# A change to a kernel

A Trainium2 kernel in raw Bass. Each change is traced through the code before it is run; then its result is given, and at the end why.

## The inputs

From the reference program:

~~~python
D_MODEL = 2048
BATCH = 1
SEQ = 256
DEPTH = 2
DEC_BATCH = 8
DEC_SEQ = 8
PAST_LEN = 2048
PAGE_SIZE = 128
N_MIXERS = 2
N_DELTA_LAYERS = (DEPTH + 1) // N_MIXERS
N_POOL_LAYERS = DEPTH // N_MIXERS
EXPAND = 2
D_INNER = EXPAND * D_MODEL
HEAD_DIM = 128
N_QK_HEADS = D_MODEL // HEAD_DIM
N_V_HEADS = D_INNER // HEAD_DIM
QK_DIM = N_QK_HEADS * HEAD_DIM
CONV_WIDTH = 4
CONV_DIM = 2 * QK_DIM + D_INNER
DELTA_IN_DIM = CONV_DIM + D_INNER + 2 * N_V_HEADS
CHUNK = 64
POOL_WINDOWS = (2, 4, 8, 16)
N_POOL_GROUPS = len(POOL_WINDOWS)
POOL_GROUP_DIM = D_INNER // N_POOL_GROUPS
POOL_BUF = max(POOL_WINDOWS) - 1
NORM_EPS = 1e-6
kernel_name = 'hybrid_gated_delta_pool_decoder_step'
_drawn_inputs = setup_inputs
def setup_inputs(seed: int = 0) -> dict:
    key = jax.random.key(seed)
    ks = jax.random.split(key, 20)
    f32 = jnp.float32
    nd, npl = N_DELTA_LAYERS, N_POOL_LAYERS
    dt = jnp.exp(jax.random.uniform(ks[7], (nd, N_V_HEADS), f32, np.log(1e-3), np.log(1e-1)))
    return {
        'x_prompt': jax.random.normal(ks[0], (BATCH, SEQ, D_MODEL), f32),
        'x_sample': jax.random.normal(ks[1], (DEC_BATCH, DEC_SEQ, D_MODEL), f32),
        'state_delta': 0.1 * jax.random.normal(ks[2], (nd, DEC_BATCH, N_V_HEADS, HEAD_DIM, HEAD_DIM), f32),
        'cache_conv': jax.random.normal(ks[3], (nd, DEC_BATCH, CONV_WIDTH - 1, CONV_DIM), f32),
        'cache_pool': jax.random.normal(ks[4], (npl, DEC_BATCH, POOL_BUF, D_INNER), f32),
        'norm_w': 1.0 + 0.02 * jax.random.normal(ks[5], (DEPTH, D_MODEL), f32),
        'final_norm_w': 1.0 + 0.02 * jax.random.normal(ks[6], (D_MODEL,), f32),
        'delta_w_in': jax.random.normal(ks[8], (nd, D_MODEL, DELTA_IN_DIM), f32) * D_MODEL ** -0.5,
        'delta_conv_w': jax.random.normal(ks[9], (nd, CONV_WIDTH, CONV_DIM), f32) * CONV_WIDTH ** -0.5,
        'delta_a_log': jnp.log(jax.random.uniform(ks[10], (nd, N_V_HEADS), f32, 1.0, 16.0)),
        'delta_dt_bias': dt + jnp.log(-jnp.expm1(-dt)),
        'delta_o_norm_w': 1.0 + 0.02 * jax.random.normal(ks[11], (nd, HEAD_DIM), f32),
        'delta_w_out': jax.random.normal(ks[12], (nd, D_INNER, D_MODEL), f32) * D_INNER ** -0.5,
        'pool_w_in': jax.random.normal(ks[13], (npl, D_MODEL, 2 * D_INNER), f32) * D_MODEL ** -0.5,
        'pool_w_group': jax.random.normal(ks[14], (npl, N_POOL_GROUPS, POOL_GROUP_DIM, POOL_GROUP_DIM), f32) * POOL_GROUP_DIM ** -0.5,
        'pool_scale': 1.0 + 0.02 * jax.random.normal(ks[15], (npl, D_INNER), f32),
        'pool_w_out': jax.random.normal(ks[16], (npl, D_INNER, D_MODEL), f32) * D_INNER ** -0.5,
    }
def setup_inputs(seed=0):
    import zlib
    import numpy as np
    out = dict(_drawn_inputs(seed))
    spreads = {}
    factors = {'final_norm_w': 2.789, 'delta_o_norm_w': 4.822, 'pool_scale': 6.801}
    for name, (base, spread) in spreads.items():
        noise = np.random.default_rng([zlib.crc32(name.encode()), seed]).standard_normal(out[name].shape)
        drawn = base * np.exp(spread * noise) if base else spread * noise
        out[name] = __import__('jax').numpy.asarray(drawn.astype(out[name].dtype))
    for name, factor in factors.items():
        out[name] = (out[name] * factor).astype(out[name].dtype)
    return out
~~~

## The kernel

This version passes the check below. Parts that the changes do not touch are left out, as marked.

~~~python
import concourse.bass as bass
from concourse import mybir
P = 128
NPT, NSEQ, SLEN = 256, 8, 8
T = NPT + NSEQ * SLEN
DM, DI = 2048, 4096
KT = DM // P
NH = DM // P
QKV = 2 * DM + DI
TAPS = 4
SW = SLEN + TAPS - 1
S_AT = NPT + TAPS - 1
CW = S_AT + NSEQ * SW
CV = CW - (TAPS - 1)
# ... lines 15 to 17 left out
PSW = SLEN + PB
PS_AT = PB + NPT
PW = PS_AT + NSEQ * PSW
# ... lines 21 to 23 left out
BL = 32
# ... lines 25 to 36 left out
J_OUT_B = J_POOL + 12 * NG
V_SCALE, V_O = 3 * KT, 5 * KT
GC, NBETA, HBETA, NBE, EGC, DEC = (5 * k for k in range(6))
EGL = 30
EGC_SWAP, NBE_ODD = 50, 52
def build(nc, x_prompt, x_sample, state_delta, cache_conv, cache_pool, norm_w, final_norm_w, delta_w_in,
          delta_conv_w, delta_a_log, delta_dt_bias, delta_o_norm_w, delta_w_out, pool_w_in, pool_w_group,
          pool_scale, pool_w_out, y_prompt, y_sample, new_sd_p, new_cc_p, new_cp_p, new_sd_s, new_cc_s, new_cp_s):
    def place(at, name, shape, dt=F32):
        size = 1 if dt == U8 else 4
        for n in shape:
            size *= n
        t = nc.alloc_sbuf_tensor_at(name, [P] + list(shape), dt, offset=at[0])
        at[0] += (size + 31) // 32 * 32
        return t
    m = [(nc.sbuf_base + 31) // 32 * 32]
    y = list(m)
    xhi = place(m, "xhi", [KT, T], F32R)
    xlo = place(m, "xlo", [KT, T], F32R)
    wraw = place(m, "wraw", [4, PK * 256])
    whi = place(m, "whi", [4, PK * 256], F32R)
    wlo = place(m, "wlo", [4, PK * 256], F32R)
    branch = place(m, "branch", [2 * KT, T])
    ident = place(m, "ident", [P])
    ones = place(m, "ones", [P])
    mask_p = place(m, "mask_p", [P])
    mask_s = place(m, "mask_s", [P])
    level = place(m, "level", [TILE_LEVELS, BL], U8)
    seqmask = place(m, "seqmask", [NSEQ])
    minushalf = place(m, "minushalf", [8])
    vecs = place(m, "vecs", [96])
    convw = place(m, "convw", [NH, 4, TAPS])
    table = place(m, "table", [NH, 53])
    small = place(m, "small", [64])
# ... lines 71 to 82 stand in the diff
    nb = place(a, "nb", [11])
    hb = place(a, "hb", [5])
    vb = place(a, "vb", [5, P])
    dec = place(a, "dec", [5, P])
    e = list(a)
    lmat = place(a, "lmat", [5, P])
    uc = list(a)
    yc = place(a, "yc", [5, BL])
    xc = place(a, "xc", [5, BL])
    p5 = place(a, "p5", [4, BL])
    udm = place(uc, "udm", [4, P])
    a[0] = max(a[0], uc[0])
    amat = place(a, "amat", [5, P])
    a_t = place(a, "a_t", [5, P])
    dec_t = place(a, "dec_t", [5, P])
    hide_p = place(a, "hide_p", [P])
    hide_s = place(a, "hide_s", [P])
    s_s = place(a, "s_s", [NSEQ, 2, P])
    s_p = place(a, "s_p", [2, P])
    up = list(a)
    ud = place(a, "ud", [2, P])
    p6 = place(up, "p6", [4, 64])
    u_m = place(a, "u_m", [3, P])
    dmask = place(a, "dmask", [4])
    o_m = amat
    cur = place(a, "cur", [53])
    cwcur = place(a, "cwcur", [4, TAPS])
    gc_next = place(a, "gc_next", [5])
    ngc = place(a, "ngc", [5])
    kept = a[0]
    kq_m = place(a, "kq_m", [2 * P + 64])
    dec_in = place(a, "dec_in", [5, P])
    n16 = place(a, "n16", [2 * 136])
# ... lines 116 to 145 left out
    gsb = place(e, "gsb", [NSEQ, 32])
# ... lines 147 to 171 left out
    ps = nc.alloc_psum_tensor("ps", [P, 8, 512], F32)
    D0, D1, D2, D3 = (ps[:, n, :] for n in (4, 5, 6, 7))
# ... lines 174 to 182 left out
    def strip_blocks(t, h):
        at = h * (BL * P + BL)
        return t.rearrange("(u y) -> u y", u=5)[:, at:at + BL * P].rearrange("u (s w) -> s u w", w=P)[:, :, 0:BL]
    sems = {}
    def E(name):
        if name not in sems:
            sems[name] = nc.alloc_semaphore(name)
        return sems[name]
# ... lines 191 to 198 left out
    def blocks(v, n):
        return v.rearrange("p (u c) -> p u c", u=n)
    def wide(v, n):
        return v.rearrange("p (u o) -> p u o", o=1).to_broadcast([P, n, P])
    def wide_row(v, n):
        return v[:].rearrange("p (o c) -> p o c", o=1).to_broadcast([P, n, P])
# ... lines 205 to 207 left out
    def sample_cols(n0, n1):
        return silu[:, n0:n1, NPT:CV].rearrange("p n (b s) -> p n b s", s=SW)[:, :, :, TAPS - 1:]
    def toks(v):
        return v.rearrange("p n (b s) -> p n b s", s=SLEN)
    def k_blocks(half):
        at = half * P
        return kq_m[:, at:at + 160].rearrange("p (b c) -> p b c", c=40)[:, :, 0:SLEN]
    def q_blocks(half):
        at = half * P + SLEN
        return kq_m[:, at:at + 160].rearrange("p (t c) -> p t c", c=80)[:, :, 0:48].rearrange(
            "p t (x d) -> p t x d", d=24)[:, :, :, 0:SLEN]
    def swapped(v, x):
        return v.rearrange("p u (t x s) -> p u t x s", x=2, s=SLEN)[:, :, :, x, :]
# ... lines 221 to 249 left out
    def k_tile(slot, k_w, hi, lo, k_x, pair, first, last, halves=(0, 1)):
# ... lines 251 to 269 left out
    sq_tok = convout[:].rearrange("p n c -> p (n c)")
    def delta_sp(sp):
# ... lines 272 to 350 left out
            if j == 10:
                strips_back(1)
            if j == 6:
                sp.wait_ge(E("diff"), 1)
                sp.wait_ge(E("hidden"), 1)
                decays(1)
            head_piece(1, HEADS + 12, j)
        with sp.Fori(2, NH) as i:
            sp.wait_ge(E("cc_t"), i)
            cache_rows(i)
            for j in range(12):
                if j == 2:
                    sp.wait_ge(E("diff"), i)
                    sp.wait_ge(E("hidden"), i)
                    decays(i)
                if j == 4:
                    cache_store(i - 1)
                if j == 5:
                    states_out(i - 2)
                if j == 9:
                    sp.wait_ge(E("m_in"), i * 16)
                    sp.wait_ge(E("delta_out"), i * 48 - 32)
                    states_in(i - 1)
                if j == 10:
                    strips_back(i)
                head_piece(i, i * 12 + HEADS, j)
        early = ht[:, 0:EARLY, :].rearrange("p k t -> p (k t)")
        for j in range(12 + PK):
            if j == 4:
                cache_store(NH - 1)
            if j == 5:
                states_out(NH - 2)
            if j == 9:
# ... lines 384 to 393 stand in the diff
            load(sp, OUT_A + j, j % 4, one_block(j % 4, w_out, PK * (j % 4), 256 * (j // 4)))
        sp.wait_ge(E("cc_dma"), 128 * NH)
        sp.wait_ge(E("ksqs1"), NH)
        sp.dma_start(ht[:, EARLY:KT, :].rearrange("p k t -> p (k t)"), ht_dram[:, EARLY * T:KT * T]
                     ).then_inc(E("ht_in"), 16)
        states_out(NH - 1)
    def delta_pool(pool):
        gp = nc.gpsimd
        for t in (ident, mask_p, tri_p, blk_s):
            gp.memset(t[:], 0.0 if t in (ident, mask_p) else 1.0).then_inc(E("consts"), 1)
        gp.memset(ones[:], 1.0).then_inc(E("consts"), 1)
        gp.memset(minushalf[:], -0.5).then_inc(E("consts"), 1)
        gp.memset(lv[:], 1.0).then_inc(E("consts"), 1)
        gp.memset(seqmask[:], 1.0).then_inc(E("consts"), 1)
        pool.wait_ge(E("consts"), 8)
        def keep_where(out, in_, base, pattern, cm, fill, op=ALU.is_ge):
            return gp.affine_select(out=out, in_=in_, compare_op=op, fill=fill, base=base, pattern=pattern,
                                    channel_multiplier=cm)
        NB = P // SLEN
        keep_where(ident[:], ident[:], 0, [[-1, P]], 1, 1.0, ALU.not_equal).then_inc(E("ident"), 1)
        pool.wait_ge(E("ident"), 1)
        gp.memset(xtok[64:P, 2, :], 0.0).then_inc(E("ident"), 1)
        pool.wait_ge(E("ident"), 2)
        keep_where(tri_p[:], tri_p[:], 0, [[1, P]], -1, 0.0).then_inc(E("consts"), 1)
        keep_where(blk_s[:], blk_s[:], 0, [[-SLEN, NB], [0, SLEN]], 1, 0.0).then_inc(E("consts"), 1)
        keep_where(mask_p[:], mask_p[:], 0, [[-1, P]], 1, NEG).then_inc(E("consts"), 1)
        pool.wait_ge(E("consts"), 11)
        keep_where(mask_s[:], mask_p[:], SLEN - 1, [[SLEN, NB], [0, SLEN]], -1, NEG).then_inc(E("consts"), 1)
        keep_where(tri_s[:], tri_p[:], 0, [[-SLEN, NB], [0, SLEN]], 1, 0.0).then_inc(E("consts"), 1)
        keep_where(blk_s[:], blk_s[:], SLEN - 1, [[SLEN, NB], [0, SLEN]], -1, 0.0).then_inc(E("consts"), 1)
        pool.wait_ge(E("ident"), 1)
        for h in range(2):
            gp.tensor_copy(shift[:, 64 * h:64 * h + 64], ident[:, 64:P]).then_inc(E("consts"), 1)
        pool.wait_ge(E("consts"), 16)
        for step, (base, pattern, cm) in enumerate(((0, [[-SLEN, NSEQ]], 1), (SLEN - 1, [[SLEN, NSEQ]], -1))):
# ... lines 429 to 433 left out
        for x in range(2):
            gp.tensor_copy(swapped(tri_w[:].rearrange("p (o c) -> p o c", o=1), 1 - x),
                           swapped(tri_s[:].rearrange("p (o c) -> p o c", o=1), x)).then_inc(E("parity"), 1)
# ... lines 437 to 469 left out
        for h in range(4):
            r = slice(BL * h, BL * h + BL)
            unit = ident[r, BL * h:BL * h + BL].rearrange("p (o c) -> p o c", o=1)
            gp.tensor_copy(pc[r, :, :], unit.to_broadcast([BL, 5, BL])).then_inc(E("consts"), 1)
            pool.wait_ge(E("consts"), 66 + h)
        def decay_hidden(i):
            pool.wait_ge(E("hide"), 3)
            pool.wait_ge(E("dec_landed"), i * 16 + 16)
            if not isinstance(i, int) or i:
                pool.wait_ge(E("at"), i)
            gp.tensor_tensor(dec_t[:, 0:4, :], dec_in[:, 0:4, :], wide_row(hide_p, 4), ALU.add)
            gp.tensor_tensor(dec_t[:, 4, :], dec_in[:, 4, :], hide_s[:], ALU.add).then_inc(E("hidden"), 1)
# ... lines 482 to 487 left out
        keep_where(hide_s[:], hide_p[:], 0, [[-SLEN, NB], [0, SLEN]], 1, -NEG).then_inc(E("hide"), 1)
# ... lines 489 to 492 left out
        def delta(n, next_hidden):
# ... lines 494 to 498 left out
            gp.tensor_tensor(hb[:, 0:4].rearrange("p (v c) -> p v c", v=2), cur[:, HBETA:HBETA + 4].rearrange("p (v c) -> p v c", v=2),
                             small[:, 11:13].rearrange("p (o c) -> p o c", o=1).to_broadcast([P, 2, 2]), ALU.mult)
# ... lines 501 to 503 left out
            gp.tensor_tensor(dmask[:], dmask[:], cur[:, DEC + 4:DEC + 5].to_broadcast([P, 4]), ALU.mult).then_inc(E("d_mask"), 1)
# ... lines 505 to 507 left out
            gp.tensor_tensor(small[:, 16:20].rearrange("p (v c) -> p v c", v=2),
                             small[:, 8:10].rearrange("p (o c) -> p o c", o=1).to_broadcast([P, 2, 2]),
                             cur[:, EGC:EGC + 4].rearrange("p (v c) -> p v c", v=2), ALU.mult)
            gp.tensor_tensor(small[:, 30:32], small[:, 10:11].to_broadcast([P, 2]), cur[:, EGC_SWAP:EGC_SWAP + 2], ALU.mult
# ... lines 512 to 520 left out
    def delta_act(act):
# ... lines 522 to 577 left out
        def cc_evac(i, bank):
            if loop_of(i):
                act.wait_ge(E("conv"), i * 16)
            act.wait_ge(E("cc_t"), i + 1)
            sc.activation(conv_strips(convin, 0, 4, 0, TAPS - 1),
                          blocks(bank[:, 384:512], 4)[:, :, 0:24].rearrange("p n (b r) -> p n b r", b=NSEQ), ACT.Copy
                          ).then_inc(E("cc_evac"), 1)
        def cc_tail(i):
# ... lines 586 to 589 left out
            sc.activation(tail[:, :, 0:24].rearrange("p n (b r) -> p n b r", b=NSEQ),
                          conv_strips(convin, 0, 4, SLEN, TAPS - 1), ACT.Copy)
            sc.activation(tail[:, :, 24:27], convin[:, :, NPT:NPT + 3], ACT.Copy).then_inc(E("tail"), 1)
        def cc_store(i):
# ... lines 594 to 596 left out
            sc.activation(cc_out[:], D3[:, 0:P], ACT.Copy).then_inc(E("cc_out"), 1)
# ... lines 598 to 600 left out
        def decays_turned(n):
            act.wait_ge(E("cur"), n)
            act.wait_ge(E("hidden"), n)
            for u in range(5):
                last = sc.activation(dec_t[:, u, :], dec_t[:, u, :], ACT.Exp, scale=-1.0, bias=ngc[:, u:u + 1])
            last.then_inc(E("dec_t"), 1)
        def silus(i, between=None):
            if loop_of(i):
                act.wait_ge(E("ksqs1"), i)
            act.wait_ge(E("conv"), i * 16 + 16)
            sc.activation(silu[:, 0:2, :], convout[:, 0:2, :], ACT.Tanh, scale=0.5).then_inc(E("tanh"), 1)
            sc.activation(silu[:, 2:4, :], convout[:, 2:4, :], ACT.Tanh, scale=0.5).then_inc(E("tanh"), 1)
            if between:
                between()
            act.wait_ge(E("silu"), i + 1)
            sc.activation(samp[:, 1, :].rearrange("p (o b s) -> p o b s", o=2, b=NSEQ),
                          sample_cols(1, 2).to_broadcast([P, 2, NSEQ, SLEN]), ACT.Copy)
            sc.activation(samp[:, 0, 0:64].rearrange("p (b s) -> p b s", b=NSEQ), sample_cols(0, 1)[:, 0], ACT.Copy)
            for x in range(2):
                sc.activation(swapped(samp[:, 3, :].rearrange("p (v c) -> p v c", v=2), 1 - x),
                              sample_cols(0, 1).rearrange("p o (t x) s -> p o t x s", x=2)[:, :, :, x, :].to_broadcast(
                                  [P, 2, NSEQ // 2, SLEN]), ACT.Copy)
            sc.activation(samp[:, 2, :].rearrange("p (o b s) -> p o b s", o=2, b=NSEQ), sample_cols(2, 4), ACT.Copy
# ... lines 624 to 627 left out
        def delta(n, split, cached, store, next_silus, tail_next, behind_squares=None, last=False):
# ... lines 629 to 638 left out
            done.then_inc(E("squares"), 1)
# ... lines 640 to 643 left out
            done.then_inc(E("squares"), 1)
            act.wait_ge(E("z_evac"), n)
            sc.activation(gate[:], zraw[:], ACT.Tanh, scale=0.5).then_inc(E("z_tanh"), 1)
# ... lines 647 to 649 left out
            for half in range(2):
                sc.activation(k_blocks(half), samp[:, 1, 32 * half:32 * half + 32].rearrange("p (b s) -> p b s", s=SLEN),
                              ACT.Copy)
                done = sc.activation(q_blocks(half), samp[:, 0, 32 * half:32 * half + 32].rearrange(
                    "p (t x s) -> p t x s", x=2, s=SLEN), ACT.Copy)
# ... lines 655 to 683 left out
            for k in range(LEVEL_16, TILE_LEVELS + 1):
                if k == TILE_LEVELS:
                    act.wait_ge(E("lp5"), n)
                    sc.activation(p5[:], blocks(D0[:, 0:P], 4), ACT.Copy).then_inc(E("p5"), 1)
# ... lines 688 to 691 left out
                else:
                    for h in (64, 0):
                        done = sc.activation(ym[h:h + BL, 0:4, h + BL:h + 64], blocks(D1[h:h + BL, 0:P], 4), ACT.Copy)
# ... lines 695 to 698 left out
            for s in range(2):
                done = sc.activation(p6[0:64, 2 * s:2 * s + 2, :], blocks(D0[64 * s:64 * s + 64, 0:P], 2), ACT.Copy)
# ... lines 701 to 703 left out
            for s in range(2):
                done = sc.activation(ym[0:64, 2 * s:2 * s + 2, 64:P], blocks(D1[64 * s:64 * s + 64, 0:P], 2), ACT.Copy)
# ... lines 706 to 708 left out
            sc.activation(u_m[:], blocks(D1[:, 0:384], 3), ACT.Copy).then_inc(E("u_sb"), 1)
# ... lines 710 to 716 left out
            sc.activation(s_p[:], blocks(D0[:, 0:256], 2), ACT.Copy).then_inc(E("s0"), 1)
# ... lines 718 to 720 left out
            sc.activation(u_m[:, 0:2, :], blocks(D2[:, 0:256], 2), ACT.Copy).then_inc(E("u_sb"), 1)
# ... lines 722 to 765 left out
    def delta_dve(dve):
# ... lines 767 to 815 left out
        v.tensor_copy(rb[:], D3[:, 0:T]).then_inc(E("rms_row"), 1)
# ... lines 817 to 821 left out
        gates = blocks(D0[:, 0:3 * P], 3)[:, :, 64:P]
        v.tensor_copy(graw[:, 0:2, :], gates[:, 0:2, :])
        v.tensor_copy(gtail[:], gates[:, 2, :]).then_inc(E("g_in"), 1)
        def evacuate(at, i, used, name):
# ... lines 826 to 829 left out
            v.tensor_tensor(convin[:, at:at + 2, TAPS - 1:S_AT], ps[:, at:at + 2, 0:NPT],
                            rb[:, 0:NPT].rearrange("p (o c) -> p o c", o=1).to_broadcast([P, 2, NPT]), ALU.mult)
            for q in range(at, at + 2):
                last = v.tensor_tensor(conv_strips(convin, q, q + 1, TAPS - 1, SLEN)[:, 0],
                                       ps[:, q, NPT:T].rearrange("p (b s) -> p b s", s=SLEN),
                                       rb[:, NPT:T].rearrange("p (b s) -> p b s", s=SLEN), ALU.mult)
# ... lines 836 to 840 left out
        def z_evac(i):
            dve.wait_ge(E("z_half"), i + 1)
            if not isinstance(i, int) or i > 0:
                dve.wait_ge(E("gate"), i)
            v.tensor_tensor(zraw[:, 0, :], ps[:, 0, 0:T], rb[:], ALU.mult).then_inc(E("z_low"), 1)
            dve.wait_ge(E("w_used"), i * 12 + (HEADS + 12))
            v.tensor_tensor(zraw[:, 1, :], ps[:, 1, 0:T], rb[:], ALU.mult).then_inc(E("z_evac"), 1)
# ... lines 848 to 852 left out
        def conv(i, half, j):
# ... lines 854 to 859 left out
            for q in range(2 * half, 2 * half + 2):
                if j == 0:
                    ins = v.tensor_scalar(convout[:, q, :], convin[:, q, 0:CV], cwcur[:, q, 0:1], None, ALU.mult)
                else:
                    dve.wait_ge(E("conv"), done + (2 * (j - 1) + q % 2 + 1))
                    ins = v.scalar_tensor_tensor(convout[:, q, :], convin[:, q, j:j + CV], cwcur[:, q, j:j + 1],
                                                 convout[:, q, :], ALU.mult, ALU.add)
                ins.then_inc(E("conv"), 1)
# ... lines 868 to 881 left out
        v.tensor_tensor(gy[:], graw[:, :, 32:64], gvec[:, 1:2, :].to_broadcast([P, 3, 32]), ALU.add).then_inc(E("g_in"), 1)
# ... lines 883 to 886 left out
        v.scalar_tensor_tensor(gg[:], gg[:], -1.0, gvec[:, 0:1, :].to_broadcast([P, 3, 32]), ALU.mult, ALU.mult
# ... lines 888 to 890 left out
        v.tensor_tensor(gsb[0:64, :, :], gg[0:64, 2:3, :].to_broadcast([64, NSEQ, 32]),
                        seqmask[0:64, :].rearrange("p (b o) -> p b o", o=1).to_broadcast([64, NSEQ, 32]), ALU.mult
# ... lines 893 to 899 left out
        for j in range(2):
            conv(0, 0, j)
        split_lo(dve, HEADS + 9, 1)
        dve.wait_ge(E("g_pe"), 3)
        gc3, gl3 = blocks(D2[:, 0:96], 3), blocks(D2[:, 96:192], 3)
# ... lines 905 to 909 left out
        for q in range(2):
            r = slice(64 * q, 64 * q + 64)
            for x in range(2):
                v.tensor_scalar(table[r, :, EGC_SWAP + x], D2[r, 192:224].rearrange("p (h v) -> p h v", v=2)[:, :, q],
# ... lines 914 to 916 left out
        v.tensor_copy(table[:, :, EGL + 4:EGL + 20].rearrange("p h (b v) -> p h b v", v=2),
                      D3[:, 0:256].rearrange("p (b h v) -> p h b v", b=NSEQ, v=2))
# ... lines 919 to 921 left out
        v.tensor_scalar(blocks(gct[:], NH), table[:, :, GC:GC + 5], -1.0, None, ALU.mult).then_inc(E("g_vec"), 1)
        for j in range(2, TAPS):
            conv(0, 0, j)
# ... lines 925 to 929 left out
        for x, at in enumerate((NBE + 4, NBE_ODD)):
            last = v.scalar_tensor_tensor(table[:, :, at], table[:, :, NBETA + 4], parity[:, x:x + 1], table[:, :, EGC + 4],
# ... lines 932 to 946 left out
        def silus(i):
            dve.wait_ge(E("tanh"), i * 2 + 1)
            v.scalar_tensor_tensor(silu[:, 0:2, :], silu[:, 0:2, :], 1.0, convout[:, 0:2, :], ALU.add, ALU.mult)
            dve.wait_ge(E("tanh"), i * 2 + 2)
            v.scalar_tensor_tensor(silu[:, 2:4, :], silu[:, 2:4, :], 1.0, convout[:, 2:4, :], ALU.add, ALU.mult
                                   ).then_inc(E("silu"), 1)
        def delta(n, d, split, conv_next, weights_next, decays_next, silus_next, qk_next, v_next, z_next, early_low=None,
                  low=None):
            split(0)
            if not low:
# ... lines 957 to 964 left out
            dve.wait_ge(E("squares"), n * 2 - 1)
            v.tensor_scalar(small[:, 3:6], small[:, 57:60], 4 * EPS, None, ALU.add).then_inc(E("sums"), 1)
            v.tensor_copy(k_tok[:], blocks(D1[:, 0:384], 3)).then_inc(E("k_tok"), 1)
            dve.wait_ge(E("sums"), n * 2 - 1)
            v.reciprocal(small[:, 21:24], small[:, 3:6]).then_inc(E("r2"), 1)
            dve.wait_ge(E("r2"), n)
            betas = cur[:, NBETA:NBETA + 20].rearrange("p (t c) -> p t c", t=2)
            scaled = nb[:, 0:10].rearrange("p (t c) -> p t c", t=2)
            for half in range(2):
                v.tensor_tensor(scaled[:, :, 2 * half:2 * half + 2], betas[:, :, 2 * half:2 * half + 2],
                                small[:, 21:23].rearrange("p (o c) -> p o c", o=1).to_broadcast([P, 2, 2]), ALU.mult)
            v.tensor_scalar(scaled[:, :, 4], betas[:, :, 4], small[:, 23:24], None, ALU.mult).then_inc(E("nb"), 1)
            dve.wait_ge(E("kk_ps"), n)
            dve.wait_ge(E("dec"), n)
            dve.wait_ge(E("nb"), n)
            for u in range(5):
                kk = D2[:, 256 * (u % 2) + P:256 * (u % 2) + 256]
                if u < 4:
                    v.scalar_tensor_tensor(lmat[:, u, :], kk, nb[:, u:u + 1], dec[:, u, :], ALU.mult, ALU.mult)
                else:
                    v.scalar_tensor_tensor(blocks(lmat[:, u, :], 2),
                                           D3[:, 64:P].rearrange("p (o c) -> p o c", o=1).to_broadcast([P, 2, 64]),
                                           nb[:, u:u + 1], blocks(dec[:, u, :], 2), ALU.mult, ALU.mult).then_inc(E("l_mat"), 1)
            v.tensor_scalar(nb[:, 10:11], cur[:, NBE_ODD:NBE_ODD + 1], small[:, 23:24], None, ALU.mult).then_inc(E("nb_odd"), 1)
            if low:
                low(2)
            dve.wait_ge(E("qkv_ps"), n * 3 - 1)
            dve.wait_ge(E("hb"), n)
            v.tensor_tensor(vb[:, 0:4, :], blocks(D0, 4), wide(hb[:, 0:4], 4), ALU.mult)
            v.tensor_scalar(vb[:, 4, :], D3[:, 384:512], hb[:, 4:5], None, ALU.mult)
            dve.wait_ge(E("squares"), n * 2)
            v.tensor_scalar(small[:, 0:3], small[:, 54:57], float(P), 4 * P * EPS, ALU.mult, ALU.add).then_inc(E("sums"), 1)
            if low:
# ... lines 998 to 1013 stand in the diff
            for m in range(1, 7):
                if m > 1:
                    dve.wait_ge(E("x16"), n * 17 - 18 + 2 * m)
                prod = t16[0:40, 0:2 * (7 - m) * m].rearrange("p (d r c) -> p d r c", d=2, c=m)
                v.tensor_tensor(prod, x8[:, :, m + 1:8, m:m + 1].to_broadcast([40, 2, 7 - m, m]),
                                x8[:, :, m:m + 1, 0:m].to_broadcast([40, 2, 7 - m, m]), ALU.mult).then_inc(E("x16"), 1)
                if m == 1:
                    v.tensor_copy(n16[0:40, 0:256:17], ones[0:40, 0:16]).then_inc(E("x16"), 1)
                dve.wait_ge(E("x16"), n * 17 - 17 + 2 * m)
                v.tensor_tensor(x8[:, :, m + 1:8, 0:m], x8[:, :, m + 1:8, 0:m], prod, ALU.add).then_inc(E("x16"), 1)
            x16 = n16[0:40, 0:256].rearrange("p (r c) -> p r c", c=16)
            terms = t16[0:40, :].rearrange("p (r c k) -> p r c k", c=8, k=8)
            half = h16[0:40, :].rearrange("p (r c) -> p r c", c=8)
            low = x16[:, 8:16, 0:8]
            def rows_by_columns(left, right):
                v.tensor_tensor(terms, left.rearrange("p r (o k) -> p r o k", o=1).to_broadcast([40, 8, 8, 8]),
                                right.rearrange("p k (o c) -> p o c k", o=1).to_broadcast([40, 8, 8, 8]), ALU.mult
                                ).then_inc(E("x16"), 1)
            dve.wait_ge(E("x16"), n * 17 - 4)
            rows_by_columns(low, x16[:, 0:8, 0:8])
            dve.wait_ge(E("x16"), n * 17 - 3)
            v.tensor_reduce(half, terms, mybir.AxisListType.X, ALU.add).then_inc(E("x16"), 1)
            dve.wait_ge(E("x16"), n * 17 - 2)
            rows_by_columns(x16[:, 8:16, 8:16], half)
# ... lines 1038 to 1043 stand in the diff
            split(5)
            dve.wait_ge(E("x_in"), n * 64)
            v.transpose(yc[:], xc[:]).then_inc(E("y3"), 1)
            conv_next(0, 2)
            conv_next(0, 3)
            split(6)
            for k in range(LEVEL_16, TILE_LEVELS + 1):
                units = 4
                if k < TILE_LEVELS:
                    dve.wait_ge(E("c_all"), 1)
                    dve.wait_ge(E(f"lp{k}"), n)
                    v.copy_predicated(half_blocks(pc[:, 0:units, :], k, 1),
                                      level[:, k:k + 1, 0:16].rearrange("p o (j b) -> p o j b", b=1 << k).to_broadcast(
                                          [P, units, 16 >> k, 1 << k]), packed(D0, units, k)).then_inc(E(f"p{k}"), 1)
                else:
                    dve.wait_ge(E("x4"), n)
                    v.tensor_copy(xm[0:BL, :, 0:BL], xc[0:BL, 0:4, :])
                    v.tensor_copy(xm[BL:64, :, BL:64], xc[BL:64, 0:4, :])
                if k < TILE_LEVELS:
                    split(3 + k)
                if k == 4:
                    dve.wait_ge(E("ksqs_ps"), n)
                    dve.wait_ge(E("rqe"), n)
                    dve.wait_ge(E("nb_odd"), n)
                    v.scalar_tensor_tensor(vb[:, 4, :], D3[:, 256:384], nb[:, 9:10], vb[:, 4, :], ALU.mult, ALU.add
                                           ).then_inc(E("r4"), 1)
                    v.tensor_scalar(o_m[:, 4, :], D3[:, 256:384], small[:, 30:31], None, ALU.mult).then_inc(E("o4"), 1)
                    dve.wait_ge(E("r4"), 2 * n - 1)
                    v.scalar_tensor_tensor(vb[:, 4, :], D3[:, 384:512], nb[:, 10:11], vb[:, 4, :], ALU.mult, ALU.add
                                           ).then_inc(E("r4"), 1)
                    dve.wait_ge(E("o4"), 2 * n - 1)
                    v.scalar_tensor_tensor(o_m[:, 4, :], D3[:, 384:512], small[:, 31:32], o_m[:, 4, :], ALU.mult, ALU.add
                                           ).then_inc(E("o4"), 1)
                if k < TILE_LEVELS:
# ... lines 1078 to 1083 left out
                else:
                    dve.wait_ge(E("lx"), n)
                    v.tensor_copy(xm[BL:64, :, 0:BL], blocks(D2[BL:64, 0:P], 4)).then_inc(E("x5"), 1)
# ... lines 1087 to 1093 left out
            v.tensor_tensor(udm[:], u_m[:, 2:3, :].to_broadcast([P, 4, P]), wide(dmask[:], 4), ALU.mult).then_inc(E("udm"), 1)
            dve.wait_ge(E("au_ps"), n * 2 - 1)
            dve.wait_ge(E("o4"), 2 * n)
            v.tensor_scalar(o_m[:, 0:4:2, :], blocks(D2[:, 0:256], 2), small[:, 8:9], None, ALU.mult)
            v.scalar_tensor_tensor(o_m[:, 4, :], D2[:, 256:384], small[:, 10:11], o_m[:, 4, :], ALU.mult, ALU.add
# ... lines 1099 to 1107 left out
                last = v.tensor_scalar(o_m[:, 2 * q + 1, :], D1[:, 256 + P * q:384 + P * q], small[:, 17 + 2 * q:18 + 2 * q],
                                       None, ALU.mult)
            last.then_inc(E("o1"), 1)
            conv_next(1, 2)
            dve.wait_ge(E("u_sb"), n * 2)
            dve.wait_ge(E("sp_ps"), n * 2 - 1)
            v.tensor_tensor(ud[:], u_m[:, 0:2, :], wide(cur[:, DEC + 1:DEC + 5:2], 2), ALU.mult).then_inc(E("ud"), 1)
            dve.wait_ge(E("au_ps"), n * 2)
            dve.wait_ge(E("o1"), n)
            v.scalar_tensor_tensor(o_m[:, 1:4:2, :], blocks(D0[:, 0:256], 2), small[:, 9:10], o_m[:, 1:4:2, :], ALU.mult, ALU.add
                                   ).then_inc(E("o_all"), 1)
            dve.wait_ge(E("sp_ps"), n * 2)
            for q in range(2):
                last = v.scalar_tensor_tensor(s_p[:, q, :], s_p[:, q, :], cur[:, EGL + 2 + q:EGL + 3 + q],
                                              D1[:, P * q:P * q + P], ALU.mult, ALU.add)
            last.then_inc(E("sp_final"), 1)
            def states(q):
                dve.wait_ge(E("ss_ps"), n)
                h = q % 2
                w = s_s[:, 4 * h:4 * h + 4, q // 2, :]
                v.tensor_tensor(w, blocks((D0, D1, D2, D3)[q], 4), w, ALU.add).then_inc(E("ss_sum"), 1)
            conv_next(1, 3)
            dve.wait_ge(E("osq"), n * 5)
            v.tensor_scalar(small[:, 24:29], small[:, 48:53], 1.0 / P, EPS, ALU.mult, ALU.add).then_inc(E("osum_sb"), 1)
            split(10)
            if early_low:
                early_low(0)
            dve.wait_ge(E("s_scaled"), n)
            states(0)
            states(1)
            dve.wait_ge(E("ro"), n)
            v.tensor_tensor(o_m[:], o_m[:], wide(small[:, 32:37], 5), ALU.mult).then_inc(E("on"), 1)
            states(2)
# ... lines 1141 to 1149 stand in the diff
            for h in range(2):
                for x in range(2):
                    last = v.scalar_tensor_tensor(swapped(b[:, h:h + 1, NPT:T], x)[:, 0],
                                                  swapped(D1[:, 64 * h:64 * h + 64].rearrange("p (o c) -> p o c", o=1), 1 - x)[:, 0],
# ... lines 1154 to 1161 stand in the diff
            conv(0, 1, j)
            if j == 1:
                split_lo(dve, HEADS + 11, 3)
# ... lines 1165 to 1172 stand in the diff
            decay_rows(i)
        with dve.Fori(1, NH - 1) as i:
            delta(i, i - 1, lambda j, i=i: split_lo(dve, i * 12 + (HEADS + LEAD + j), (LEAD + j) % 4),
                  lambda half, j, i=i: conv(i, half, j), lambda i=i: head_tables(i), lambda i=i: decay_exponents(i),
                  lambda i=i: silus(i), lambda i=i: qk_evac(i), lambda i=i: v_evac(i), lambda i=i: z_evac(i))
        def last_z():
            z_evac(NH - 1)
            dve.wait_ge(E("z_evac"), NH)
            for pair in range(2):
                v.tensor_copy(small[:, 14 + pair:15 + pair], ones[:, 0:1]).then_inc(E(f"free{pair}"), 1)
        i = NH - 1
        delta(i, i - 1, lambda j: split_lo(dve, i * 12 + (HEADS + LEAD + j), (LEAD + j) % 4),
              lambda half, j: conv(i, half, j), lambda: head_tables(i), lambda: decay_exponents(i), lambda: silus(i),
              lambda: qk_evac(i), lambda: v_evac(i), last_z, early_low=branch_lo)
        def early_job(j):
            dve.wait_ge(E("w_used"), OUT_A + 4 * j + 4)
            dve.wait_ge(E("ht_in"), 16)
            tiles = ht[:, 2 * j:2 * j + 2, :]
            v.tensor_tensor(tiles, ps[:, 2 * (j % 2):2 * (j % 2) + 2, 0:T], tiles, ALU.add).then_inc(E(f"free{j % 2}"), 1)
        def out_split(j):
            split_lo(dve, OUT_A + LEAD + j, (LEAD + j) % 4)
            if j in (5, 9):
                early_job(j // 4 - 1)
        delta(NH, NH - 1, out_split, lambda half, j: None, lambda: None, lambda: None, lambda: None, lambda: None,
              lambda: None, lambda: None, low=branch_lo)
        early_job(2)
    def delta_pe(pe):
        mm = nc.tensor.matmul
        tr = nc.tensor.transpose
        def one(out, lhsT, rhs):
            return mm(out, lhsT, rhs, start=True, stop=True)
        pe.wait_ge(E("ident"), 1)
        for _ in range(24):
# ... lines 1206 to 1247 left out
        def project(i, at, count):
            for p in range(at, at + count):
                job, k = p // KT, p % KT
                n = i * 12 + (HEADS + p // PK)
                if p < PK and not isinstance(i, int):
                    if p == 0:
                        first_piece(n, (("z_low", i), ("z_evac", i)))
                    continue
                if k == 0 and not isinstance(i, int):
                    pe.wait_ge(E(("z_evac", "v_evac", "qk_evac")[job]), i if job < 2 else i + 1)
                if k == 0 and not isinstance(i, int) and job == 1:
                    pe.wait_ge(E("squares"), i * 2)
# ... lines 1260 to 1276 left out
        def cache_out(i):
            pe.wait_ge(E("tail"), i + 1)
            pe.wait_ge(E("ident"), 1)
            tr(D3[:, 0:P], tail[:].rearrange("p n c -> p (n c)"), ident[:]).then_inc(E("cc_o"), 1)
# ... lines 1281 to 1288 left out
        for m, rows in enumerate((P, P, 64)):
            last = one(D3[:, P * m:P * m + rows], ones[0:rows, :], diag[0:rows, P * m:P * m + rows])
# ... lines 1291 to 1306 left out
        for q in range(3):
            one(D2[:, 32 * q:32 * q + 32], (tri_p if q < 2 else tri_s)[:], gg[:, q, :])
        for q in range(3):
            one(D2[:, 96 + 32 * q:128 + 32 * q], (ones if q < 2 else blk_s)[:], gg[:, q, :])
        pe.wait_ge(E("parity"), 3)
        one(D2[:, 192:224], tri_w[:], gg[:, 2, :])
        one(D3[:, 0:256], ones[0:64, :], gsb[0:64, :, :].rearrange("p b h -> p (b h)")).then_inc(E("g_pe"), 1)
# ... lines 1314 to 1323 left out
        one(D2[:, 0:1], ident[:], ones[:, 0:1]).then_inc(E("pe_round"), 1)
        def delta(n, fill, first, cached_landed, cached_in, cached_out, cached_gone):
# ... lines 1326 to 1329 left out
            tr(D1[:, 0:P], silu[:, 1, 0:P], ident[:])
            tr(D1[:, P:2 * P], silu[:, 1, P:2 * P], ident[:])
            tr(D1[:, 2 * P:3 * P], samp[:, 1, :], ident[:]).then_inc(E("qkv_ps"), 1)
            cached_in()
            k_t = (silu[:, 1, 0:P], silu[:, 1, P:2 * P], samp[:, 1, :])
            q_t = (silu[:, 0, 0:P], silu[:, 0, P:2 * P], samp[:, 3, :])
            qk_t = (silu[:, 0:2, 0:P], silu[:, 0:2, P:2 * P], samp[:, 0:2, 0:64])
            tr(D3[:, 3 * P:4 * P], samp[:, 2, :], ident[:])
            for u in range(4):
                last = tr(D0[:, P * u:P * u + P], silu[:, 2 + u // 2, P * (u % 2):P * (u % 2) + P], ident[:])
# ... lines 1340 to 1343 left out
            for u in range(3):
                last = one(blocks(D2[:, 256 * u:256 * u + 256] if u < 2 else D3[:, 0:P], 2), k_t[u], qk_t[u])
# ... lines 1346 to 1352 left out
            def states_part(part):
                if part == 0:
                    pe.wait_ge(E("at"), n)
                    pe.wait_ge(E("kq_m"), n)
                    pe.wait_ge(E("state_landed"), n * 32)
                for b in (part, part + 2):
                    for j in range(4):
                        h, q = j % 2, j // 2
                        at = h * P + 32 * b
                        last = mm(D3[32 * j:32 * j + 32, 256 + P * part:384 + P * part], kq_m[:, at:at + 32],
# ... lines 1363 to 1395 left out
            for u in range(4):
                last = one(D2[BL:64, BL * u:BL * u + BL], p5[0:BL, u, :], xc[0:BL, u, :])
# ... lines 1398 to 1421 left out
            for q, u in enumerate((0, 2, 4)):
                last = one(D2[:, P * q:P * q + P], a_t[:, u, :], u_m[:, q, :])
# ... lines 1424 to 1430 left out
            one(D1[:, 256:512], silu[:, 0, P:2 * P], sp2).then_inc(E("ksqs1"), 1)
# ... lines 1432 to 1435 left out
            for q, u in enumerate((1, 3)):
                last = one(D2[:, P * q:P * q + P], ym[:, u, :], vb[:, u, :])
# ... lines 1438 to 1440 left out
            for q, u in enumerate((1, 3)):
                last = one(D0[:, P * q:P * q + P], a_t[:, u, :], u_m[:, q, :])
# ... lines 1443 to 1451 left out
            for j, bank in enumerate((D0, D1, D2, D3)):
# ... lines 1453 to 1460 left out
        def beside(i):
            at = [0]
            def fill(count):
                count = 48 - at[0] if count is None else count
                project(i, at[0], count)
                at[0] += count
# ... lines 1467 to 1479 left out
        def beside_last():
            at = [0]
            def fill(count):
                count = 48 - at[0] if count is None else count
                for p in range(at[0], at[0] + count):
# ... lines 1485 to 1490 left out
                    if k == 0:
                        pe.wait_ge(E(f"free{job % 2}"), job // 2 + 1)
                        if job == 1:
                            pe.wait_ge(E("squares"), NH * 2)
# ... lines 1495 to 1500 left out
                at[0] += count
# ... lines 1502 to 1742 left out
    def mix_sp(sp):
        sp.dma_start(new_cp_s[0, :, 0:PB - SLEN, :], cache_pool[0, :, SLEN:PB, :]).then_inc(E("cp_dma"), 16)
        cp = cache_pool[0].rearrange("b r c -> (b r) c")
        for gi in range(NG):
            base = POOL + 40 * gi
            wg = pool_w_group[0, gi].rearrange("(k p) c -> p k c", p=P)
            def cached_and_z(t):
                sp.wait_ge(E("cp_t"), t + (4 * gi + 1))
                sp.dma_start(cp_in[0:NSEQ * PB, :], cp[:, bass.ds(t * 256 + 1024 * gi, 256)]).then_inc(E("cp_landed"), 16)
# ... lines 1752 to 1771 left out
    def mix_act(act):
# ... lines 1773 to 1775 left out
        def cached_out(t, gi):
# ... lines 1777 to 1779 left out
            sc.activation(cp_out[0:79, :], D2[0:79, 0:256], ACT.Copy).then_inc(E("cp_out"), 1)
            act.wait_ge(E("cp_out"), t + (g4 + 1))
            c = bass.ds(t * 256 + (1024 * gi - 256), 256)
            act.dma_start(new_cp_s[0, :, PB - SLEN:PB, c], cp_out[0:64, :]).then_inc(E("cp_dma"), 16)
            act.dma_start(new_cp_p[0, 0, :, c], cp_out[64:79, :]).then_inc(E("cp_dma"), 16)
        def tile(gi, t):
# ... lines 1786 to 1792 left out
            sc.activation(pool_strips(ubuf, 0, PB), blocks(D1[:, 0:256], 2)[:, :, 0:NSEQ * PB].rearrange(
                "p n (b r) -> p n b r", b=NSEQ), ACT.Copy).then_inc(E("strips"), 1)
# ... lines 1795 to 1801 left out
            sc.activation(toks(ptail[:, :, 0:64]), pool_strips(ubuf, PB, SLEN), ACT.Copy)
# ... lines 1803 to 1826 left out
    def mix_dve(dve):
# ... lines 1828 to 1830 left out
        def tile(gi, t):
# ... lines 1832 to 1842 left out
            v.tensor_tensor(ubuf[:, :, PB:PS_AT], ps[:, 0:2, 0:NPT],
                            rb2[:, 0:NPT].rearrange("p (o c) -> p o c", o=1).to_broadcast([P, 2, NPT]), ALU.mult)
            for h in range(2):
                last = v.tensor_tensor(pool_strips(ubuf, PB, SLEN)[:, h], ps[:, h, NPT:T].rearrange("p (b s) -> p b s", s=SLEN),
                                       rb2[:, NPT:T].rearrange("p (b s) -> p b s", s=SLEN), ALU.mult)
# ... lines 1848 to 1868 left out
            for h in range(2):
                v.scalar_tensor_tensor(toks(pooled[:, h:h + 1, NPT:T])[:, 0], pool_strips(src, o, SLEN)[:, h], 1.0 / win,
                                       pool_strips(ubuf, PB, SLEN)[:, h], ALU.mult, ALU.subtract)
            v.tensor_tensor(pooled[:, :, 0:PB], src[:, :, o:o + PB], rcount[:, gi:gi + 1, 0:PB].to_broadcast([P, 2, PB]),
# ... lines 1873 to 1884 left out
            v.tensor_tensor(s2, ps[:, 2:4, 0:T], rb2[:].rearrange("p (o c) -> p o c", o=1).to_broadcast([P, 2, T]), ALU.mult
# ... lines 1886 to 1910 left out
    def mix_pe(pe):
        for c, name in enumerate(("cp_t", "cp_o")):
            nc.tensor.matmul(D3[:, c:c + 1], ident[:], ones[:, 0:1], start=True, stop=True).then_inc(E(name), 1)
        def tail_rows(t, gi):
            pe.wait_ge(E("ptail"), t + (4 * gi + 1))
            pe.wait_ge(E("cp_out"), t + 4 * gi)
            for h in range(2):
                last = nc.tensor.transpose(D2[0:79, P * h:P * h + P], ptail[:, h, :], ident[:])
            last.then_inc(E("cp_o"), 1)
        def tile(gi, t):
# ... lines 1921 to 1936 left out
            for h in range(2):
                last = nc.tensor.transpose(D1[:, P * h:P * h + NSEQ * PB], cp_in[0:NSEQ * PB, P * h:P * h + P],
                                           ident[0:NSEQ * PB, 0:NSEQ * PB])
# ... lines 1940 to 1996 left out
_OUTS = ((1, NPT, DM), (NSEQ, SLEN, DM), (1, 1, 2 * NH, P, P), (1, 1, TAPS - 1, QKV), (1, 1, PB, DI),
         (1, NSEQ, 2 * NH, P, P), (1, NSEQ, TAPS - 1, QKV), (1, NSEQ, PB, DI))
# ... lines 1999 to 2014 left out
~~~

## The check

Each version is built for the chip and then run in the instruction-level simulator with its race detector on. The run must end, and the outputs must be finite and agree with the reference within bounds. A version can fail by a data race, a semaphore race, a deadlock, NaN or inf, wrong values, a read of memory that it has not written, or a refusal by the build. The simulator fills memory that was never written with NaN and refuses most reads of bytes that still belong to an earlier tile.

## Change 1, to the kernel above

~~~diff
--- before.py
+++ after.py
@@ -71,12 +71,12 @@
     shared = m[0]
     a = [shared]
     convin = place(a, "convin", [4, CW])
+    convout = place(a, "convout", [4, CV])
     zraw = place(a, "zraw", [2, T])
     cc_in = place(a, "cc_in", [P])
     cc_out = place(a, "cc_out", [P])
     tail = place(a, "tail", [4, 32])
     silu = place(a, "silu", [4, CV])
-    convout = place(a, "convout", [4, CV])
     gate = place(a, "gate", [2, T])
     samp = place(a, "samp", [4, P])
     k_tok = place(a, "k_tok", [3, P])
@@ -384,10 +384,9 @@
                 sp.wait_ge(E("m_in"), NH * 16)
                 sp.wait_ge(E("delta_out"), 48 * (NH - 1) + 16)
                 states_in(NH - 1)
-            if j == 8:
-                sp.wait_ge(E("conv"), 16 * NH)
+                sp.wait_ge(E("silu"), NH)
                 sp.wait_ge(E("tail"), NH)
-                sp.wait_ge(E("gate"), NH)
+                sp.wait_ge(E("squares"), 2 * NH)
                 sp.dma_start(early, ht_dram[:, 0:EARLY * T]).then_inc(E("ht_in"), 16)
             if j == 10:
                 strips_back(NH)
@@ -998,16 +997,19 @@
                 split(1)
                 low(3)
             split(2)
-            dve.wait_ge(E("dec_t"), n)
-            for q in range(2):
-                v.tensor_tensor(a_t[:, 2 * q:2 * q + 2, :], blocks(D2, 2)[:, :, 0:P], dec_t[:, 2 * q:2 * q + 2, :], ALU.mult)
-            for x in range(2):
-                last = v.tensor_tensor(swapped(blocks(a_t[:, 4, :], 2), 1 - x),
-                                       swapped(D3[:, 0:64].rearrange("p (o c) -> p o c", o=1), x).to_broadcast(
-                                           [P, 2, NSEQ // 2, SLEN]), swapped(blocks(dec_t[:, 4, :], 2), x), ALU.mult)
-            last.then_inc(E("at"), 1)
-            dve.wait_ge(E("z_tanh"), n)
-            v.scalar_tensor_tensor(gate[:], gate[:], 1.0, zraw[:], ALU.add, ALU.mult).then_inc(E("gate"), 1)
+            def scores():
+                dve.wait_ge(E("dec_t"), n)
+                for q in range(2):
+                    v.tensor_tensor(a_t[:, 2 * q:2 * q + 2, :], blocks(D2, 2)[:, :, 0:P], dec_t[:, 2 * q:2 * q + 2, :], ALU.mult)
+                for x in range(2):
+                    last = v.tensor_tensor(swapped(blocks(a_t[:, 4, :], 2), 1 - x),
+                                           swapped(D3[:, 0:64].rearrange("p (o c) -> p o c", o=1), x).to_broadcast(
+                                               [P, 2, NSEQ // 2, SLEN]), swapped(blocks(dec_t[:, 4, :], 2), x), ALU.mult)
+                last.then_inc(E("at"), 1)
+                dve.wait_ge(E("z_tanh"), n)
+                v.scalar_tensor_tensor(gate[:], gate[:], 1.0, zraw[:], ALU.add, ALU.mult).then_inc(E("gate"), 1)
+            if not low:
+                scores()
             split(3)
             x8 = n16[0:40, :].rearrange("p (d y) -> p d y", y=136)[:, :, 0:128].rearrange("p d (r c) -> p d r c", c=16)
             dve.wait_ge(E("m_in"), n * 16)
@@ -1038,6 +1040,8 @@
             dve.wait_ge(E("x16"), n * 17 - 1)
             v.tensor_reduce(low, terms, mybir.AxisListType.X, ALU.add).then_inc(E("x16"), 1)
             split(4)
+            if low:
+                scores()
             qk_next()
             conv_next(0, 0)
             conv_next(0, 1)
@@ -1141,9 +1145,11 @@
             states(3)
             if early_low:
                 early_low(1)
+                z_next()
+                silus_next()
             else:
                 silus_next()
-            z_next()
+                z_next()
             dve.wait_ge(E("pe_round"), n + 1)
             b = branch[:, bass.ds(d * 2, 2), :]
             v.scalar_tensor_tensor(b[:, :, 0:NPT], blocks(D0, 2), vecs[:, V_O:V_O + 1], gate[:, :, 0:NPT], ALU.mult, ALU.mult)
@@ -1154,8 +1160,6 @@
                                                   vecs[:, V_O:V_O + 1], swapped(gate[:, h:h + 1, NPT:T], x)[:, 0],
                                                   ALU.mult, ALU.mult)
             last.then_inc(E("dve_round"), 1)
-            if early_low:
-                silus_next()
             split(11)
         v_evac(0)
         for j in range(TAPS):
@@ -1165,8 +1169,8 @@
         split_lo(dve, HEADS + 12, 0)
         silus(0)
         split_lo(dve, HEADS + 13, 1)
+        z_evac(0)
         decay_exponents(0)
-        z_evac(0)
         v.tensor_copy(small[:, 62:63], ones[:, 0:1]).then_inc(E("dve_round"), 1)
         def head_tables(i):
             conv_weights(i)
~~~

### Trace

1. The diff, hunk by hunk.
 - Layout: `convout` moves from behind `silu` to right behind `convin`. `zraw`, `cc_in`, `cc_out`, `tail` and `silu` shift up.
 - `delta_sp` tail: the early `ht` load moves from j == 8 to j == 9. Its waits on `conv` 16·NH and `gate` NH become `silu` NH and `squares` 2·NH; `tail` NH stays.
 - DVE `delta`: the code that forms `a_t` and `gate` (reads D2, D3, `dec_t`, `zraw`; increments `at` and `gate`) becomes `scores()`, called under `if not low:` before `split(3)`.
 - DVE `delta`: a second call, `if low: scores()`, after `split(4)`.
 - End of `delta`: `z_next` and `silus_next` swap places in the ordinary heads; with `early_low` both now come before `pe_round`.
 - Prologue: `z_evac(0)` goes before `decay_exponents(0)`.

2. Layout. CW = 259 + 8·11 = 347 and CV = 344. `convin` takes 4·347·4 = 5552 bytes, rounded to 5568; `convout` takes 5504; `zraw` takes 2560. The total does not change, so space is not at issue. The `early_job` calls cover `ht` tiles 0 to 5, which is 6·1280 = 7680 bytes. If `ht` starts at `shared` (that line is left out), those bytes previously ended inside `zraw` (5568 to 8128) and now end inside `convout` (5568 to 11072).

3. Does the early load still wait for every user of those bytes? `convin` is read by the convolutions and by `cc_tail`. `silu` NH follows tanh of the last `convout`, which follows `conv` 16·NH; `tail` NH covers the ACT reader. `convout` is also `sq_tok`, and `squares` 2·NH plausibly covers its use as scratch. Whether the later `osq` squares also write there is left out. `zraw` is no longer under the 7680 bytes, so dropping `gate` NH agrees with the layout.

4. Can the later position of that load deadlock? At j == 9 SP already waited on `m_in` NH·16. DVE waits on `squares` 2n ahead of `split(2)`, before `x16`, and `early_job(0)` stands in `split(5)`, behind `m_in`. The printed edges make no cycle: `ht_in` is wanted only after all that SP now waits for.

5. Which calls of `scores()` run? The parameter is `low=None`, and only `delta(NH, ..., low=branch_lo)` sets it. In heads 1 to NH−1 it is None at `if not low:`, so `scores()` runs there. Is `low` still that parameter at `if low:` after `split(4)`? Between the two calls stands `low = x16[:, 8:16, 0:8]`, in the body of the same `delta`. This rebinds the local name to an access pattern, and `v.tensor_reduce(low, terms, ...)` uses it as such. The test after `split(4)` therefore sees the access pattern, an ordinary object and not None. The nested `rows_by_columns` does not alter this. Nothing printed makes the object false.

6. So heads 1 to NH−1 execute `scores()` twice, and head NH executes it once, at the second site. Before the change no printed line read `low` after the rebinding, so the clash did no harm.

7. Values under two calls. The first forms gate = (tanh + 1)·z in place. The second waits `z_tanh` n, already met, and forms ((tanh + 1)·z + 1)·z. `branch` then multiplies by this `gate`. That is finite and wrong, and would fail the comparison if the run got so far.

8. Semaphores under two calls. `last.then_inc(E("at"), 1)` runs twice a head: `at` stands at 2 after head 1, 4 after head 2, 2n after head n below NH. Its waiters still expect n: PE `states_part(0)` has `pe.wait_ge(E("at"), n)`, and Pool `decay_hidden(i)` has `pool.wait_ge(E("at"), i)`.

9. Head 1: the first call raises `at` to 1. PE may then run `states_part`, whose other waits are `kq_m` 1 and `state_landed` 32, and write `D3[..., 256 + P * part:...]`. The second `scores()` still has to read `D3[:, 0:64]`, in the same bank. Could another printed wait hold PE off until after that read? The exact place of the `states_part` call is left out, but its own waits supply none.

10. Head 2: `at` is already 2 before either call of this head. The waits of `states_part` are `at` 2 (met by head 1), `kq_m` 2 (ACT copies of `samp`) and `state_landed` 64 (a DMA). None requires the `scores()` of head 2. PE may thus write D3 while DVE reads `D3[:, 0:64]`, or before. A middle head, n = 8, is looser still: `at` is 14 on entry and the wait asks for 8. Head NH enters with 2·(NH−1) = 30 against 16, so its single late `scores()` is not waited for either. The Trainium skill's PSUM page says TensorE writing and VectorE reading one bank and quadrant at once is a collision even on disjoint columns. The matmul outputs at partitions 32·j cover the quadrants that DVE reads.

11. The same lost edge touches SBUF. Pool's `decay_hidden` can overwrite `dec_t` with only `dec_landed` left to hold it back; where `decay_exponents` sits in `delta` is left out, so that one stays open.

12. End of `delta`: does `z_next` before `pe_round` harm `gate`? `z_evac` writes `zraw` from banks 0 and 1, while the branch product reads `gate`, and the ACT tanh into `gate` belongs to the next head behind `z_evac`. What holds that ACT write until the branch product has read `gate` is left out. In the ordinary heads `z_next` stood before the product already; only its order with `silus_next` changed.

13. Prologue swap: `z_evac(0)` reads `ps[:, 0..1]` and `rb` and needs `z_half` 1 and `w_used` HEADS + 12. `decay_exponents(0)` now waits behind it, and no printed wait of `z_evac(0)` depends on it.

14. Weighing. The rebound `low` runs `scores()` twice in every head but the last. This doubles `at`, so PE's writes into D3 are no longer ordered with DVE's score reads from head 2 on, and probably not in head 1. A race detector should meet that before the outputs are compared. The doubly applied gate gives certainly wrong values if the race is not reported. The forecast is a data race, with wrong values second.

Verdict before the run: it fails with a data race (chance of passing: 4 in 100).

### Result

The version failed with a data race.

~~~text
RaceCondition: Single-core race (core 0)
READ(dec_t_87) without proper synchronization with prior op WRITE(dec_t_87) which is Pool instruction #102, but this READ is only synchronized with Pool instructions through #96.
Prior Instruction I-1920 :  PL TensorTensor wait:S[at]>=R[Pool_Pool_delta_pool_fori_1886_i_snap_1889] out=[dt.float32@dec_t_87_set:[[640, 128], [1, 512]]] in=[dt.float32@dec_in_101_set:[[640, 128], [1, 512]], dt.float32@hide_p_88_set:[[128, 128], [0, 4], [1, 128]]] op=AluOpType.add 
Current Instruction I-4139 : DVE TensorTensor wait:S[dec_t]>=R[DVE_DVE_delta_dve_fori_3977_i_snap_3980] out=[dt.float32@a_t_86_set:[[640, 128], [1, 256]]] in=[dt.float32@ps_set+3072:[[4096, 128], [256, 2], [1, 128]], dt.float32@dec_t_87_set:[[640, 128], [1, 256]]] op=AluOpType.mult 
~~~

## Trying a fix

Steps 5, 6, 8 and 11 found it: rebinding `low` doubled `at`. Pool #102 writes `dec_t` once the first call's `at` increment lets it; I-4139, the first product of the second `scores()` call, reads it synchronized only through #96. The repair must decide before the rebinding; renaming could miss left-out uses.

~~~diff
--- before.py
+++ after.py
@@ -1009,5 +1009,6 @@
                 dve.wait_ge(E("z_tanh"), n)
                 v.scalar_tensor_tensor(gate[:], gate[:], 1.0, zraw[:], ALU.add, ALU.mult).then_inc(E("gate"), 1)
-            if not low:
+            scores_late = low is not None
+            if not scores_late:
                 scores()
             split(3)
@@ -1041,5 +1042,5 @@
             v.tensor_reduce(low, terms, mybir.AxisListType.X, ALU.add).then_inc(E("x16"), 1)
             split(4)
-            if low:
+            if scores_late:
                 scores()
             qk_next()
~~~

Each head now calls `scores()` once, so `at` and `gate` reach n after head n and the waits of Pool and PE hold again. The last head keeps its late call. Remaining risks are left-out users of `convout` under the early `ht` load, and a cycle if PE waits for `at` before freeing the pieces that `split(3)` or `split(4)` needs. Neither shows in the printed lines, so passing is likelier than not. Chance of passing: 74 in 100.

The patched version passed the check.

The run bears out the repair: with the choice fixed before the rebinding, the race is gone and the outputs agree; the patched version was not run on a chip. It cures the fault and gives nothing up: `scores()` runs once a head, still late in head NH. No printed line shows another such slip. The layout, early load and reordered calls passed together only, so none is proven alone.

## Why change 1 failed

The code sets the rule: one `at` increment per head, because Pool waits for a count of i and PE for n. Before the change one unconditional block per head gave that, and its increment followed the block's reads of `dec_t`. A chip would meet the fault too: the Trainium skill's architecture overview says engines synchronize only through semaphores, and the second call also multiplies `gate` by `zraw` again.

The trace in hindsight. The forecast of a data race was right. Steps 5 and 8 decided it. Step 14 ranked "PE's writes into D3" as the race, but the message names Pool's write of `dec_t` against DVE's read, which step 11 had left open; the message does not report the D3 overlap. Step 6 is false in "no printed line read `low` after the rebinding": `rows_by_columns(low, ...)` and `tensor_reduce(low, ...)` did, as data, though none tested it as a flag. Steps 1 and 12 are false on the end of `delta`: in the ordinary heads `silus_next()` stays ahead of `z_next()`, so nothing swaps there; only the `early_low` head changes, where `silus_next()` moves ahead of the `pe_round` wait. Steps 9 and 10 rested on the unprinted place of the `states_part` call, and steps 3 and 12 on left-out lines.

To carry over. When a late branch on a parameter is added to a long Python kernel function, check whether that name is rebound in between, then count the semaphore increments per loop trip that the branches really emit.
